# A change to a kernel

A Trainium2 kernel in raw Bass. Each change is traced through the code before it is run; then its result is given, and at the end why.

## The inputs

From the reference program:

~~~python
D_MODEL = 2048
BATCH = 1
SEQ = 256
DEPTH = 1
LRU_WIDTH = D_MODEL
LRU_HEADS = 16
LRU_HEAD_DIM = LRU_WIDTH // LRU_HEADS
CONV_W = 4
LRU_C = 8.0
HEAD_DIM = 128
N_Q_HEADS = 16
N_KV_HEADS = 4
GQA_GROUP = N_Q_HEADS // N_KV_HEADS
WINDOW = 128
ATTN_WIDTH = N_Q_HEADS * HEAD_DIM
KV_WIDTH = N_KV_HEADS * HEAD_DIM
N_BRANCHES = 2
C_IN = 2 * LRU_WIDTH + ATTN_WIDTH + 2 * KV_WIDTH + N_BRANCHES * D_MODEL
SPLITS = tuple(np.cumsum([LRU_WIDTH, LRU_WIDTH, ATTN_WIDTH, KV_WIDTH, KV_WIDTH]).tolist())
FFN_HIDDEN = int(math.ceil(8 * D_MODEL / 3 / 256) * 256)
N_MOD = 6
EPS = 1e-6
HYENA_WIDTH = 1024
CONV_WIDTH = 3
FILTER_EMB_DIM = 33
FILTER_HIDDEN = 64
DECAY_TARGET = 1e-2
FAST_DECAY_PCT = 0.3
SLOW_DECAY_PCT = 1.5
DECAY_SHIFT = 0.05
N_HEADS = 8
QK_NOPE_DIM = 128
QK_ROPE_DIM = 64
V_HEAD_DIM = 128
Q_LORA_RANK = 512
KV_LORA_RANK = 256
ROPE_THETA = 10000.0
Q_BLOCK = 128
ATTN_WIDTH_2 = N_HEADS * V_HEAD_DIM
MIX_WIDTH = HYENA_WIDTH + ATTN_WIDTH_2
D_FF = 5632
def setup_inputs(seed=0):
    out = dict(first_inputs(seed))
    for name, value in second_inputs(seed + 1).items():
        if name != "x":
            out[name + "_2"] = value
    return out
def setup_inputs(seed=0):
    import zlib
    import numpy as np
    out = dict(_drawn_inputs(seed))
    spreads = {}
    factors = {'norm1_g': 3.307,
     'b_in': 3.093,
     'conv_b': 3.752,
     'lru_ba': 8.0,
     'lru_bx': 8.0,
     'sinks': 6.008,
     'norm2_g': 3.456,
     'q_norm_gain_2': 7.015,
     'ffn_conv_b_2': 5.156,
     'filt_b1_2': 2.819}
    for name, (base, spread) in spreads.items():
        noise = np.random.default_rng([zlib.crc32(name.encode()), seed]).standard_normal(out[name].shape)
        drawn = base * np.exp(spread * noise) if base else spread * noise
        out[name] = __import__('jax').numpy.asarray(drawn.astype(out[name].dtype))
    for name, factor in factors.items():
        out[name] = (out[name] * factor).astype(out[name].dtype)
    return out
~~~

## The kernel

This version passes the check below. Parts that the changes do not touch are left out, as marked.

~~~python
from collections import defaultdict
from contextlib import ExitStack
import numpy as np
import concourse.bass as bass
import concourse.mybir as mybir
F32 = mybir.dt.float32
F32R = mybir.dt.float32r
ALU = mybir.AluOpType
ACT = mybir.ActivationFunctionType
AX = mybir.AxisListType
P = 128
S = 256
DM = 2048
KT = 16
NHID = 44
CHUNKS = [range(0, 16), range(16, 32), range(32, 44)]
HIDDEN = [range(c.start // 4, c.stop // 4) for c in CHUNKS]
EPS = 1e-6
RING = 6
USLOTS = 5
# ... lines 21 to 27 stand in the diff
for _name, _w in [("norm1_g", 16), ("b_in", 88), ("conv_w", 64), ("conv_b", 16), ("lru_ba", 16), ("lru_bx", 16),
                  ("lru_lambda", 16), ("norm2_g", 16), ("c", 16), ("ada_b", 96), ("sinks", 16),
                  ("pre_mix_gain_2", 16), ("hyena_conv_w_2", 72), ("hyena_conv_b_2", 24), ("hyena_bias_2", 8),
                  ("q_norm_gain_2", 4), ("kv_norm_gain_2", 2), ("hyena_out_gain_2", 8), ("attn_out_gain_2", 8),
                  ("pre_ffn_gain_2", 16), ("ffn_conv_w_2", 132), ("ffn_conv_b_2", 44), ("filt", 5)]:
    PV[_name] = _n
    _n += _w
NPV = _n
class Signal:
    def __init__(self, sem, by=1):
        self.sem, self.by, self.n, self.after = sem, by, 0, {}
    def __call__(self, *names):
        self.n += self.by
        for name in names:
            self.after[name] = self.n
        return self.sem, self.by
    def __getitem__(self, name):
        return self.sem, self.after.get(name, 0)
    def last(self):
        return self.sem, self.n
class Dry:
    def op(self, *a, **k):
        return self
    activation = tensor_tensor = scalar_tensor_tensor = tensor_scalar = tensor_copy = op
    reciprocal = tensor_reduce = memset = tensor_tensor_scan = matmul = transpose = op
    dma_start = then_inc = wait_ge = op
class Waits:
    def __init__(self, e):
        self.e, self.seen = e, {}
    def wait_ge(self, sem, v):
        if v > self.seen.get(id(sem), 0):
            self.e.wait_ge(sem, v)
            self.seen[id(sem)] = v
class Ring:
    def __init__(self, aps, home):
# ... lines 63 to 69 left out
class Background:
    def __init__(self):
        self.steps, self.first, self.second, self.width = 0, [], [], 2
    def later(self, g):
        self.second.append([g, self.steps])
    def step(self):
        self.steps += 1
        if self.first:
            if next(self.first[0], "end") == "end":
                self.first.pop(0)
            return
        for x in self.second[:self.width]:
            if self.steps - x[1] >= SPACE[self.width]:
                x[1] = self.steps
                if next(x[0], "end") == "end":
                    self.second.remove(x)
                return
    def drain(self):
        while self.first or self.second:
            self.step()
class Soon:
    def __init__(self):
        self.left = []
    def add(self, g):
        self.left.append(g)
    def step(self):
        self.left[:] = [g for g in self.left if next(g, "end") != "end"]
    def all(self):
        while self.left:
            self.step()
SPACE = {2: 2, 3: 3}
RAMPS = {"w_in": tuple(range(NU)), "w_up2": (0, NHID, 1, NHID + 1)}
ADA_PACE = ((72, 112, 150, 255, 284, 322), (0, 20, 45, 97, 97, 129))
def halves(tiles):
    return [(*tile, half) for tile in tiles for half in range(2)]
FIRST = halves([("w_in", i) for i in range(NU)])
SOONER = 2
WARM = (6, 12, 13)
LAG = 5
SMALL = 16
FRONT_ENTRIES = 4
def ring_plan():
    plan = []
    for kt in range(KT):
        units = [FIRST[2 * k + i] for k, at in SPLIT.items() if at == kt for i in range(2)]
        for n in range(FRONT_ENTRIES):
            plan.append(("first", kt, n))
            if n % 2 and units:
                plan.append(units.pop(0))
    w = [("w_in", o) for o in range(NU, 16)]
    w += [("w_in", 48 + o) for o in range(8)]
    w += [("w_in", 32 + o) for o in range(16)]
    w += [("w_in", 16 + o) for o in range(16)]
    for n in range(4):
        w += [("w_mix", 4 * n + i) for i in range(4)] + [("w_lru_out", 4 * n + i) for i in range(4)]
    w += [("w_mix", 16 + i) for i in range(16)]
    w += [("w_attn_out", i) for i in range(16)]
    w += [("w_o", o) for o in range(16)]
    base = 0
    for c in CHUNKS:
        for h in c[::4]:
            if h == 0:
                w += [("w_ffn_in", a + i) for i in range(4) for a in (0, NHID)]
            else:
                w += [("w_ffn_in", a + h + i) for a in (0, NHID) for i in range(4)]
        w += [("w_ffn_out", base + j) for j in range(len(c))]
        base += len(c)
    ada = halves([("ada", s, j) for s in range(4, 12) for j in range(8)])
    for n, item in enumerate(halves(w), 2 * NU):
        plan.append(item)
        while ada and np.interp(n, *ADA_PACE) > 128 - len(ada):
            plan.append(ada.pop(0))
    assert not ada
    first, plan = plan, []
    for j in range(8):
        plan += [("w_in2", 8 + j), ("w_in2", 16 + j)]
        if j == 1:
            plan += [("w_u2", i) for i in (1, 0, 2, 3, 4)]
    plan += [("w_in2", j) for j in range(8)]
    plan += [("w_out2", o) for o in range(16)]
    base = 0
    for c in CHUNKS:
        for h in c:
            plan += [("w_up2", h), ("w_up2", NHID + h)]
        plan += [("w_down2", base + j) for j in range(len(c))]
        base += len(c)
    return first + halves([("w_c2", j) for j in range(7)]) + halves(plan)
# ... lines 157 to 183 left out
def width(key):
    return MOVING.get(key[0], P)
# ... lines 186 to 190 left out
GROUPS = [[("u", o) for o in range(NU)], PAIR, [("gg", 0), ("gu", 0), ("gg", 1), ("gu", 1)]]
# ... lines 192 to 194 left out
    banks, before, half, half_before, holder, n, m, halves_of = {}, {}, {}, {}, [None] * 4, 0, 0, [None] * 2
# ... lines 196 to 204 left out
        for tb, i in enumerate(own):
# ... lines 206 to 212 left out
def units_of_gemms():
    begin, at = {}, 0
    for k, n in ORDER:
        n = -(-n // CK_TILES) * UNIT if k[0] == "ck" else n * width(k)
        begin[k] = [u for u in range(at // UNIT, (at + n - 1) // UNIT + 1) if at <= u * UNIT < at + n]
        at += n
    for g in GROUPS:
        begin[g[0]] = [u for k in g for u in begin[k]]
    assert at % UNIT == 0
    return begin, at // UNIT
BEGIN, NUNITS = units_of_gemms()
PLAN = ring_plan()
UNIT_OF = {}
_units = [u for u in range(NUNITS) if u not in RAW]
for _i, _k in enumerate(PLAN):
    if _k[0] not in ("ada", "first"):
        UNIT_OF[_i] = _units[len(UNIT_OF)]
assert len(UNIT_OF) == len(_units)
ADA_END = {k[1]: i for i, k in enumerate(PLAN) if k[0] == "ada"}
ADA_SUM = {}
for _s in range(4, 12):
    ADA_SUM.setdefault(max(UNIT_OF[i] for i in range(ADA_END[_s]) if i in UNIT_OF) + 1, []).append(_s)
EXTRA = BEGIN["wo", 3][4:]
def slots_in_turn():
    slot, before, last, n, u = {}, {}, [None] * USLOTS, 0, 0
    while u < NUNITS:
        if u in EXTRA:
            slot[u], before[u] = USLOTS + EXTRA.index(u), None
            u += 1
            continue
        both = [u, u + 1] if u in RAW else [u]
        for v in both:
            slot[v], before[v] = n % USLOTS, last[n % USLOTS]
        last[n % USLOTS] = both[-1]
        n, u = n + 1, both[-1] + 1
    return slot, before
SLOT, BEFORE = slots_in_turn()
def fed_until(u):
    more = max(0, min(len(EXTRA), u - (EXTRA[0] - USLOTS - 1)))
    v = min(u + USLOTS, NUNITS)
    while v < min(u + USLOTS + more, NUNITS) and (BEFORE[v] is None or BEFORE[v] < u):
        v += 1
    return v
FIRST_END = {k[1]: i for i, k in enumerate(PLAN) if k[0] == "first"}
# ... lines 257 to 263 stand in the diff
LAST = [GATED[4 * q + 3] for q in range(4)]
STEPS = LAST[3] + 8
def ramp_steps():
    out, begun, ready = [], 0, 0
    for j in range(KT):
        row = []
        while ready < min(j + 4, KT):
            if begun < KT:
                row.append(("begin", begun))
                begun += 1
            if begun > ready + 1 or begun == KT:
                row.append(("end", ready))
                ready += 1
        out.append(row)
    return out
RAMP_STEPS = ramp_steps()
def program(nc, d, out):
    with ExitStack() as ctx:
        _program(nc, d, out, ctx)
def _program(nc, d, out, ctx):
    def sb(name, shape, dt=F32):
        return ctx.enter_context(nc.sbuf_tensor(name, shape, dt))
    def overlay(*views):
        made = []
        for name, shape, dt in views[:-1]:
            with nc.sbuf_tensor(name, shape, dt) as t:
                made.append(t)
        return made + [sb(*views[-1])]
    def signal(name, by=1):
        s = Signal(ctx.enter_context(nc.semaphore("s_" + name)), by)
        signals.append(s)
        return s
    signals = []
    W = sb("W", [P, RING, 1024])
    WH, WHf = overlay(("WH", [P, USLOTS, UNIT], F32R), ("WHf", [P, USLOTS, UNIT], F32))
    WL, WLf = overlay(("WL", [P, USLOTS, UNIT], F32R), ("WLf", [P, USLOTS, UNIT], F32))
    WU = [x[:, i, :] for x in (WHf, WLf) for i in range(USLOTS)]
# ... lines 301 to 307 left out
    XA_, XAf = overlay(("XA", [P, KT, 512], F32R), ("XAf", [P, 8192], F32))
    XA = [XA_[:, k, :] for k in range(KT)]
    XB_, XBf = overlay(("XB", [P, KT, 512], F32R), ("XBf", [P, 8192], F32))
    XB = [XB_[:, k, :] for k in range(KT)]
    RES = sb("RES", [P, 2, DM])
    G1 = sb("G1", [P, KT, S])
# ... lines 314 to 341 left out
    def part(name, tb, n=0):
# ... lines 343 to 347 left out
    def scalars(name, kind):
        if kind == 0 and PARTS[name] == 1:
            c = 2 * sum(PARTS[k] for k in list(PARTS)[:list(PARTS).index(name)])
        else:
            c = 58 + 20 * kind + 2 * list(PARTS).index(name)
# ... lines 353 to 355 left out
    def total(name, tb=None):
        return by_half(scalars(name, 0), tb)
    def rooted(name, tb=None):
        return by_half(scalars(name, 1), tb)
    def inverse_of(name, tb=None):
        return by_half(scalars(name, 2), tb)
    def event_of(name, tb=None):
# ... lines 363 to 373 left out
    xt_ = [XAf[:, 512 * k + S:512 * k + 2 * S] for k in range(KT)]
# ... lines 375 to 401 left out
    idft_b = G2[:, 3072:4096].rearrange("p (a b f) -> p a b f", a=2, b=2)
    utok = G3[:, 0:2048].rearrange("p (b n) -> p b n", b=2)
    CI = [G3[:, 2048 + 264 * i:2048 + 264 * i + 258] for i in range(3)]
    CO = [G3[:, 2840 + S * i:2840 + S * (i + 1)] for i in range(2)]
    kpz = G3[:, 3352:3864].rearrange("p (a n) -> p a n", a=2)
    ST2 = [G3[:, 4120 + 8 * i:4128 + 8 * i] for i in range(3)]
    vt2 = ACC[:, :, :]
    prod = ACC[:, :, 0:512]
    QP = XBf[:, 3072:4096].rearrange("p (a n) -> p a n", a=4)
    cq = XBf[:, 4096:5120].rearrange("p (b n) -> p b n", b=2)
    ckp = XBf[:, 5120:5760].rearrange("p (b n) -> p b n", b=2)
    ck, pe = ckp[:, :, 0:S], ckp[:, :, S:320]
    pe2 = XBf[:, 5760:6016].rearrange("p (b r n) -> p b r n", b=2, r=2)
    rope = XBf[:, 6016:6272].rearrange("p (b a n) -> p b a n", b=2, a=2)
    qp = XBf[:, 6272:7296].rearrange("p (b n) -> p b n", b=2)
    qr = XBf[:, 7296:7808]
    PB2 = [XBf[:, 512 * i:512 * (i + 1)] for i in range(3)]
    PT2 = [XBf[:, 1536 + 512 * i:2048 + 512 * i] for i in range(3)]
    KF = XBf[:, 4096:8192].rearrange("p (a f n) -> p a f n", a=2, f=2)
    UF = XBf[:, 0:4096].rearrange("p (a f n) -> p a f n", a=2, f=2)
    INV2 = G3[:, 3352:3608]
    MXT = G1[:, :, :].rearrange("p a n -> p (a n)").rearrange("p (b n) -> p b n", b=2)
    CI2 = [G3[:, 264 * i:264 * i + 258] for i in range(3)]
    CO2 = [G3[:, 792 + S * i:792 + S * (i + 1)] for i in range(2)]
    FT = G2[:, :].rearrange("p (b n) -> p b n", b=2)
    GAIN = G3[:, 1304:3352]
    OUT = MXT
    kf_dram = nc.dram_tensor("kf", [P, 4096], F32, kind="Internal").ap()
    gate_dram = {g: nc.dram_tensor(g, [1, DM], F32, kind="Internal").ap() for g in GATE_ROWS}
    SCALE, SC2 = float(P) ** -0.5, float(192) ** -0.5
    ALLK = list(range(KT))
    JUNK, JUNK2, JUNK3 = G1[:, 0:2, :].rearrange("p a n -> p (a n)"), G2[:, 3584:4096], ACC[:, 0, 0:512]
    MIXK = [*range(8, 16), *range(8)]
    landed = [signal(f"ring{i}", 16) for i in range(RING)]
    first = [signal(f"first{i}", 16) for i in range(len(WU))]
# ... lines 437 to 442 stand in the diff
    turned = signal("pe_turn")
    summed = signal("pe_sum")
    lrp = signal("pe_lru")
    scp = signal("pe_score")
    ptp = signal("pe_turn_p")
    pvp = signal("pe_pv")
    ufp = signal("pe_spectrum")
    ivp = signal("pe_inverse")
    hi = signal("act_hi")
    eh = signal("act_half")
    sl = signal("act_small")
    cp = signal("act_turn")
    sqr = signal("act_square")
    rt = signal("act_root")
    ea = signal("act_gemm")
    eu = signal("act_u")
    hx = signal("act_h")
    xs = signal("act_xs")
    xh = signal("act_x_hi")
    lra = signal("act_lru")
    ta = signal("act_temp")
    fn = signal("act_func")
    exa = signal("act_exp")
    ptc = signal("act_copy_p")
    oc = signal("act_head_out")
    ufa = signal("act_spectrum")
    lo = signal("dve_lo")
    adv = signal("dve_ada")
    md = signal("dve_mod")
    sv = signal("dve_small")
    fv = signal("dve_filter")
    sqa = signal("dve_sum")
    iv = signal("dve_inv")
    tv = signal("dve_temp")
    xl = signal("dve_x_lo")
# ... lines 478 to 481 left out
    el = signal("dve_merge")
# ... lines 483 to 487 left out
        return PS[BANKS[key][i]][:, :]
    def half_of(key):
        return EV[HALF[key]]
    def chunk(n):
        return slice(512 * n, 512 * (n + 1))
    def freed(key, tb):
        if key in GROUPS[0]:
            return [eu[key]]
        if key[0] == "mx":
            return [ev[key] if tb else ev["mx half", key[1]], sqr["m", tb, key[1]]]
        if key[0] in ("wo", "fd"):
            return [rs[key, tb]]
        if key[0] in ("ml", "lo", "ma", "ao"):
            return [(ev if key[0] in ("ml", "ma") else el)[key, tb]]
        if key[0] in ("fg", "fu"):
            return [(fn if key[0] == "fg" else el)["f", key[1], tb]]
        return [(ea if key[0] in ("cq", "ck", "vn") else ev)[key]]
    def sync(e):
        w = Waits(e)
        e.dma_start(PVT[:, :], d["pv"]).then_inc(*loaded["pv"]("pv"))
        e.dma_start(IDN[:, :], d["ident"]).then_inc(*loaded["id"]("id"))
        e.dma_start(zT, d["zT"]).then_inc(*loaded["z"]("zT"))
        e.dma_start(w1, d["filt_w1_2"]).then_inc(*loaded["z"]("w1"))
        e.dma_start(w2, d["filt_w2"]).then_inc(*loaded["z"]("w2"))
        e.dma_start(w3, d["filt_w3"]).then_inc(*loaded["w3"]("w3"))
        for n, kind in enumerate(PLAN):
            if n == SOONER:
                e.dma_start(RES[:, :, :], d["x"]).then_inc(*loaded["x"]("x"))
                e.dma_start(win, d["window"]).then_inc(*loaded["win"]("win"))
                e.dma_start(CS, d["dft"]).then_inc(*loaded["cs"]("cs"))
            if n >= RING:
                m = n - RING
                w.wait_ge(*(lo[UNIT_OF[m]] if m in UNIT_OF else adv[m]))
            if kind[0] == "first":
                src = d["ada_first"][FRONT_ENTRIES * kind[1] + kind[2]]
            else:
# ... lines 524 to 529 stand in the diff
        for u in RAW:
            n = FIRST_BEGIN[u // 2]
            w.wait_ge(*landed[n % RING][n])
            if BEFORE[u] is not None:
                w.wait_ge(*mm["unit", BEFORE[u]])
            _, tile, half = FIRST[u]
            e.dma_start(WU[raw(u)], d["w_in"][tile][:, half * 1024:(half + 1) * 1024]).then_inc(*first[raw(u)](u))
        w.wait_ge(*landed[(START - 1) % RING][START - 1])
        w.wait_ge(*sl["kf", 7])
        e.dma_start(kf_dram, G1[:, :, :].rearrange("p a n -> p (a n)")).then_inc(*stored("kf"))
        w.wait_ge(*turned["x", 7])
        e.dma_start(lw, d["lru_w"]).then_inc(*loaded["lw"]("lw"))
        w.wait_ge(*flp["kf", 7])
        e.dma_start(mask, d["mask"]).then_inc(*loaded["mask"]("mask"))
        for n in range(6):
            if n >= 2:
                w.wait_ge(*ev[("ml", n - 2), 1])
            e.dma_start(MIXROW[:, n % 2, :], d["mixrow"][n]).then_inc(*loaded[f"mix{n % 2}"](n))
        def gate_row(g, row, name):
            w.wait_ge(*sl["gate", g])
            e.dma_start(gate_dram[g].rearrange("a (c p) -> c (a p)", p=P), GATE_T[g]).then_inc(*stored(g))
            w.wait_ge(*stored[g])
            e.dma_start(row, gate_dram[g].to_broadcast([P, DM])).then_inc(*loaded[name](name))
        w.wait_ge(*pvp["a", 15])
        gate_row("g1", ROW1, "row1")
        for n in (6, 7):
            w.wait_ge(*ev[("ma", n - 6), 1])
            e.dma_start(MIXROW[:, n % 2, :], d["mixrow"][n]).then_inc(*loaded[f"mix{n % 2}"](n))
        w.wait_ge(*rs[("wo", 3)])
        e.dma_start(GAINF, d["gain"][0]).then_inc(*loaded["gainf"]("gainf"))
        gate_row("g2", ROW2, "row2")
        w.wait_ge(*mm[("fd", 2, 3)])
        e.dma_start(rope, d["rope"]).then_inc(*loaded["rope"]("rope"))
        w.wait_ge(*stored["kf"])
        w.wait_ge(*cp["qp", 1])
        w.wait_ge(*mv["kp"])
        w.wait_ge(*mm[("qp", 0)])
        e.dma_start(XBf[:, 4096:8192], kf_dram).then_inc(*loaded["kf"]("kf"))
        w.wait_ge(*pvp["b", 7])
        e.dma_start(dft_b, d["dft"]).then_inc(*loaded["dft"]("dft"))
        e.dma_start(idft_b, d["idft"]).then_inc(*loaded["idft"]("idft"))
        w.wait_ge(*ufp[1, 1, 1])
# ... lines 572 to 581 stand in the diff
        bg = Background()
        misc, spare = Ring([x[:, :] for x in PS[3:7]], BANK), Ring([x[:, :] for x in PS[0:3]], BANK)
        done = {"column": 0}
        def mul(o, l, r, start, stop):
            return e.matmul(o, l, r, start=start, stop=stop, skip_group_check=True)
        def c_row():
            w.wait_ge(*sl["c"])
            w.wait_ge(*loaded["id"]["id"])
            for i in range(4):
                for j in range(4):
                    k = 4 * i + j
                    m = mul(CROW_BANKS[i][:, j * P:(j + 1) * P], SM[:, k:k + 1].to_broadcast([P, P]), IDN[:, :], j == 0, True)
                m.then_inc(*crp(i))
        def columns(n, last=False):
            u, c = divmod(done["column"], UNIT)
            done["column"] += n
            if c == 0:
                bg.step()
                if u in RAW:
                    w.wait_ge(*first[raw(u)][u])
                else:
                    w.wait_ge(*lo[u])
            elif c == LOWS and bg.width > 2:
                bg.step()
            if n == MOVING["ck"] and (last or c + 2 * n > UNIT):
                done["column"] = (u + 1) * UNIT
            ends = [("unit", u)] if done["column"] == (u + 1) * UNIT else []
            if u in RAW:
                return WU[raw(u)][:, c:c + n], None, ends
            return slot(u, False)[:, c:c + n], slot(u, True)[:, c:c + n], ends
        def pair(b, X, kt, whi, wlo, first=False, last=False, narrow_first=False):
            if narrow_first:
                mul(b[:, S:2 * S], wlo, X[kt][:, 0:S], False, False)
                return mul(b, whi, X[kt], False, last)
            mul(b, whi, X[kt], first, False)
# ... lines 617 to 635 left out
        def three(key, X, kt, tb, whi, wlo, first, last):
            b, t = bank_of(key, tb)[:, 0:width(key)], slice(tb * P, (tb + 1) * P)
            mul(b, X[kt][:, t], whi, first, False)
# ... lines 639 to 671 left out
        def moving_pair(keys, X, name, turn_half, make):
# ... lines 673 to 692 left out
            for k in range(EARLY, KT, EARLY):
                for key in keys:
                    for kt in range(k, k + EARLY):
                        w.wait_ge(*xl[name, kt])
                        last = kt == KT - 1
# ... lines 698 to 703 left out
                        if key == keys[0] and kt % 2 and kt + 3 < KT:
                            make("begin", kt + 3)
        def first_tiles(begin, end):
            for t in range(begin, end):
                kt, o = divmod(t, NU)
                b, begins, ends = bank_of(("u", o))[:, o % 2 * S:(o % 2 + 1) * S], t < NU and o % 2 == 0, kt == KT - 1
# ... lines 710 to 713 left out
                if kt in SPLIT:
# ... lines 715 to 722 left out
                names += [("h", kt)] if o == NU - 1 else []
                if names:
                    m.then_inc(*mm(*names))
        def group(keys, X, name, turn_half, make, row):
# ... lines 727 to 751 left out
            for kt in range(EARLY, KT - 2):
# ... lines 753 to 760 left out
            for what, i in RAMP_STEPS[KT - 2] + RAMP_STEPS[KT - 1]:
                make(what, i)
            for kt, key, whi, wlo, names in sorted(tiles((KT - 2, KT - 1)), key=lambda x: keys.index(x[1])):
                w.wait_ge(*xl[name, kt])
                last = kt == KT - 1
# ... lines 766 to 805 left out
        def filters():
            for n in range(4):
                ch, tb = divmod(n, 2)
                at = slice(tb * P, (tb + 1) * P)
# ... lines 810 to 814 left out
                mul(b, fs[:, 1, at], w3[:, chunk(ch)], True, True).then_inc(*flp(("s", n)))
# ... lines 816 to 818 left out
                mul(b, fs[:, 3, at], w3[:, chunk(ch)], True, True).then_inc(*flp(("d", n)))
# ... lines 820 to 855 left out
        for kind in FRONT:
            next(xt if kind == "x" else flt)
        for kind in LATER:
            next(xt if kind == "x" else flt)
        first_tiles(0, NU * KT)
# ... lines 861 to 874 left out
        bg.first.append(lru())
# ... lines 876 to 918 left out
        while bg.first:
# ... lines 920 to 922 left out
        def mg_turn(n):
            for j in range(2):
                b, old = misc.take(("mg", n, j), xl, ("mg", n, j))
                w.wait_ge(*old)
                w.wait_ge(*el["mg", n, 1])
# ... lines 928 to 954 left out
        def f_turn(c):
            for j in range(2):
                b, old = misc.take(("f", c, j), xl, ("f", c, j))
                w.wait_ge(*old)
                w.wait_ge(*el["f", c, 1])
# ... lines 960 to 970 left out
        for ci, ch in enumerate(CHUNKS):
# ... lines 972 to 979 left out
            for n in range(4):
                moving(("fd", ci, n), XB, list(range(len(ch))), ("f", ci),
                       fourth=(lambda: f_turn(HIDDEN[ci][-1])) if n == 0 else None)
                if ci == 2:
                    bg.first.append(first_out(n))
        moving(("cq", 0), XA, ALLK, "xn")
        moving(("ck", 0), XA, ALLK)
        while bg.first:
            bg.step()
        def row_of(name, signal=cp, until=None):
# ... lines 990 to 1124 left out
        for j in range(8):
# ... lines 1126 to 1132 left out
            for i in INVERSE.get(j, []):
# ... lines 1134 to 1157 left out
    def scalar(e):
# ... lines 1159 to 1164 left out
        def high(u):
            n = ENTRY[u]
            w.wait_ge(*landed[n % RING][n])
            w.wait_ge(*(mm["ao", 3] if u in EXTRA else mm["unit", BEFORE[u]]))
            copy(slot(u, False), W[:, n % RING, :]).then_inc(*hi(u))
        def boundary(u):
            bg.step()
            while fed[0] < fed_until(u):
                high(fed[0])
# ... lines 1174 to 1177 left out
        def units(key, ready=False, part=slice(None)):
# ... lines 1179 to 1184 left out
        def group(keys, make, first=0):
            for j in range(KT):
                for what, i in RAMP_STEPS[j]:
                    if i >= first:
# ... lines 1189 to 1213 left out
        def root(name, n, tb=None):
# ... lines 1215 to 1226 left out
        for i in range(4):
            w.wait_ge(*crp[i])
            copy(CROW[:, chunk(i)], CROW_BANKS[i][:, :]).then_inc(*sl(("crow", i)))
# ... lines 1230 to 1241 left out
            for n in range(8):
                ch, a, f = n // 4, n // 2 % 2, n % 2
                w.wait_ge(*flp["kf", n])
                copy(kf[:, a, f, ch * 512:(ch + 1) * 512], BANK["kf", n]).then_inc(*sl(("kf", n)))
                yield
        def x_turns():
            w.wait_ge(*loaded["x"]["x"])
            for tb in range(2):
                token_square("x", tb, 0, RES[:, tb, :], XS[:, tb, :])
            root("x", DM)
            w.wait_ge(*iv["x"])
            w.wait_ge(*sqr["x", 1, 0])
            for n in range(2):
                for tb in range(2):
                    c = slice(1024 * n, 1024 * (n + 1))
                    e.activation(XS[:, tb, c], RES[:, tb, c], ACT.Copy, scale=inverse_of("x", tb)).then_inc(
                        *xs(("x", n, tb)))
            yield
            for j in range(8):
                w.wait_ge(*turned["x", j])
                both = XAf[:, 1024 * j:1024 * (j + 1)].rearrange("p (k n) -> p k n", k=2)
                copy(both[:, :, S:2 * S], BANK["x", j].rearrange("p (k n) -> p k n", k=2)).then_inc(*cp(("x", j)))
                yield
        def h_made(i):
            w.wait_ge(*sv["sc1", i])
            w.wait_ge(*cp["x", i // 2])
            e.activation(xt_[i], xt_[i], ACT.Identity, scale=SC[:, i:i + 1], bias=MOD[:, 2 * i:2 * i + 1]).then_inc(*hx(i))
            w.wait_ge(*hx[i])
            copy(XA[i][:, 0:S], xt_[i]).then_inc(*xh(("h", i)))
        fed[0] = 2 * NU
        flt, xt = filters(), x_turns()
        next(xt)
        for kind in FRONT:
            next(xt if kind == "x" else flt)
        for kind in LATER:
# ... lines 1277 to 1286 stand in the diff
            fed[0] += 1
        for o in range(NU):
            if fed[0] - 2 * NU <= 8 * o // NU and fed[0] < 2 * NU + USLOTS:
                high(fed[0])
                fed[0] += 1
            w.wait_ge(*mm[("u", o | 1)])
            e.activation(UP[o][:, 3:3 + S], bank_of(("u", o))[:, o % 2 * S:(o % 2 + 1) * S], ACT.Identity,
                         bias=pv("b_in", o)).then_inc(*eu(("u", o)))
        def modulated(what, i):
            if what == "begin":
                w.wait_ge(*mm[("wo", 3)])
                w.wait_ge(*turned["h2", i // 2])
                src = BANK["h2", i // 2][:, i % 2 * S:(i % 2 + 1) * S]
                kw = {"scale": SC[:, i:i + 1], "bias": MOD[:, 48 + i:49 + i]}
                e.activation(XA[i][:, 0:S], src, ACT.Identity, **kw).then_inc(*xh(("h2", i)))
                w.wait_ge(*xl["h2", i - 4])
                e.activation(TEMP["h2", i], src, ACT.Identity, **kw).then_inc(*ta(("h2", i)))
        def lru():
            for t in range(STEPS):
                for h in range(16):
                    if t == GATED[h]:
                        q, c = h // 4, slice(h % 4 * S, (h % 4 + 1) * S)
                        R4, I4 = LS[:, 2 * (q % 2), :], LS[:, 2 * (q % 2) + 1, :]
                        w.wait_ge(*lrp[h])
                        if q >= 2:
                            w.wait_ge(*lrv["scan", 4 * q - 5])
                        e.activation(R4[:, c], BANK["lru", h][:, 0:S], ACT.Sigmoid, bias=pv("lru_ba", h))
                        e.activation(I4[:, c], BANK["lru", h][:, S:2 * S], ACT.Sigmoid,
                                     bias=pv("lru_bx", h)).then_inc(*lra(("gate", h)))
                for q in range(4):
                    R4, T4, A4 = LS[:, 2 * (q % 2), :], LS[:, 4, :], LS[:, 5, :]
                    if t == LAST[q] + 1:
                        w.wait_ge(*lra["gate", 4 * q + 3])
                        w.wait_ge(*sv["sp"])
                        if q >= 1:
# ... lines 1322 to 1341 left out
        bg.first.append(lru())
# ... lines 1343 to 1374 left out
        while bg.first:
            bg.step()
        for o in range(16):
# ... lines 1378 to 1382 left out
            soon.add(split(XB, o, t, "yl", el, ("gt", o)))
# ... lines 1384 to 1404 left out
        for n in range(4):
# ... lines 1406 to 1412 left out
            gate(("ma", n), n, GM[:, :, chunk(n)])
# ... lines 1414 to 1416 left out
        def later_square(name, i, acc, src, signal, event, scale=None):
# ... lines 1418 to 1426 left out
        def squares_of(name, n, key):
            w.wait_ge(*el["ao", 15])
            for tb in range(2):
                w.wait_ge(*rs[key, tb])
                token_square(name, tb, n, RES[:, tb, chunk(n)], JUNK)
# ... lines 1432 to 1453 left out
        w.wait_ge(*el["ao", 15])
        w.wait_ge(*rs[key, 0])
        token_square("r1", 0, 3, RES[:, 0, chunk(3)], JUNK)
# ... lines 1457 to 1461 left out
        token_square("r1", 1, 3, RES[:, 1, chunk(3)], JUNK)
# ... lines 1463 to 1465 left out
        for i, u in enumerate(BEGIN[PAIR[0]][:PAIR_STEPS]):
            if EARLY + i < KT:
                modulated("begin", EARLY + i)
            boundary(u)
        def first_out(n):
            for _ in squares_of("f", n, ("fd", 2, n)):
                yield
            for tb in range(2):
                w.wait_ge(*rs["gf", n, tb])
                token_square("g", tb, n, RES[:, tb, chunk(n)], JUNK)
# ... lines 1476 to 1550 left out
        def v_out(n):
            w.wait_ge(*mm[("vn", n)])
            w.wait_ge(*md[11])
            for tb in range(2):
                copy(vt2[:, tb, chunk(n)], bank_of(("vn", n), tb)).then_inc(
# ... lines 1556 to 1583 left out
        w.wait_ge(*stored["g2"])
# ... lines 1585 to 1630 left out
        for j in range(7):
# ... lines 1632 to 1643 left out
            for i in INVERSE.get(j, []):
# ... lines 1645 to 1682 left out
        def mixed_squares(n):
            for tb in range(2):
                token_square("h", tb, n, RES[:, tb, chunk(n)], JUNK3)
# ... lines 1686 to 1709 left out
        for ci, ch in enumerate(CHUNKS):
            for j, hh in enumerate(ch):
# ... lines 1712 to 1722 left out
                soon.add(split(XB, j, t, ("f2", ci), el, ("f2", hh)))
            for n in range(4):
                key = ("gd", ci, n)
                if key in BY_HALF:
# ... lines 1727 to 1729 left out
                    token_square("e", 0, n, FT[:, 0, chunk(n)], JUNK3)
# ... lines 1731 to 1734 left out
                    token_square("e", 1, n, FT[:, 1, chunk(n)], JUNK3)
# ... lines 1736 to 1738 left out
                if ci == 2:
                    for tb in range(2):
                        w.wait_ge(*ev["gd", 2, n] if tb else ev["gd half", n])
                        token_square("e", tb, n, FT[:, tb, chunk(n)], JUNK3)
        assert fed[0] == NUNITS
    def vector(e):
# ... lines 1745 to 1755 left out
        def entry(n):
            if n in UNIT_OF:
                u = UNIT_OF[n]
# ... lines 1759 to 1761 left out
            if PLAN[n][0] == "first":
                _, kt, i = PLAN[n]
                modulation(n, i % 2, (FRONT_ENTRIES * kt + i) % (2 * ADA_PARTS))
                return
            _, s, j, half = PLAN[n]
# ... lines 1767 to 1773 left out
        def feed(upto):
            while done["entry"] < len(PLAN):
                n = done["entry"]
                while n not in UNIT_OF:
                    n += 1
                if UNIT_OF[n] >= upto:
                    return
                for m in range(done["entry"], n + 1):
                    entry(m)
                done["entry"] = n + 1
# ... lines 1784 to 1790 left out
        def boundary(u):
            bg.step()
            for s in ADA_SUM.get(u, ()):
                mod_sum(s)
            feed(fed_until(u))
# ... lines 1796 to 1798 left out
        def units(key, ready=False, part=slice(None)):
# ... lines 1800 to 1805 left out
        def group(keys, make, first=0):
            for j in range(KT):
                for what, i in RAMP_STEPS[j]:
                    if i >= first:
# ... lines 1810 to 1826 left out
        def add_parts(name, tb=None):
# ... lines 1828 to 1830 left out
        def invert(name, tb=None):
# ... lines 1832 to 1876 left out
        def filters():
            for n in range(4):
# ... lines 1879 to 1881 left out
                tt(pq[:, 0, tb, chunk(ch)], BANK["ps", n], win[:, tb, chunk(ch)], ALU.mult).then_inc(*fv(("s", n)))
                w.wait_ge(*flp["d", n])
                tt(pq[:, 1, tb, chunk(ch)], BANK["pd", n], win[:, tb, chunk(ch)], ALU.mult).then_inc(*fv(("d", n)))
                yield
        def h_scale(kt):
            w.wait_ge(*adv[FIRST_END[kt]])
# ... lines 1888 to 1892 left out
            stt(SC[:, kt:kt + 1], MOD[:, 2 * kt + 1:2 * kt + 2], 1.0, pv("norm1_g", kt), ALU.add,
                ALU.mult).then_inc(*sv(("sc1", kt)))
        def h_low(i):
            w.wait_ge(*xh["h", i])
            if i not in SPLIT:
                w.wait_ge(*mm["h", i])
            tt(XA[i][:, S:2 * S], xt_[i], XA[i][:, 0:S].bitcast(F32), ALU.subtract).then_inc(*xl(("h", i)))
        for n, _ in enumerate(filters()):
            if n == 2:
                invert("x")
        def softplus():
            w.wait_ge(*sl["exp"])
            yield chain(ts(lp[2], lp[1], 2.0, None, ALU.add))
            yield chain(e.reciprocal(lp[2], lp[2]))
            yield chain(tt(lp[2], lp[1], lp[2], ALU.mult))
            yield chain(tt(lp[3], lp[2], lp[2], ALU.mult))
            yield chain(ts(lp[4], lp[3], 1.0 / 19, 1.0 / 17, ALU.mult, ALU.add))
            for k in (15, 13, 11, 9, 7, 5, 3, 1):
                yield chain(tt(lp[4], lp[4], lp[3], ALU.mult))
                yield chain(ts(lp[4], lp[4], 1.0 / k, None, ALU.add))
            yield chain(tt(lp[4], lp[4], lp[2], ALU.mult))
            yield chain(ts(lp[0], pv("lru_lambda", 0, 16), -1.0, 0.0, ALU.mult, ALU.max))
            yield chain(stt(lp[0], lp[4], 2.0, lp[0], ALU.mult, ALU.add))
            ts(SP, lp[0], 8.0, None, ALU.mult).then_inc(*sv())
            ts(SN, lp[0], -8.0, None, ALU.mult).then_inc(*sv("sp"))
        def up_edges():
            w.wait_ge(*flp["kf", 7])
            for h in range(16):
                e.memset(UP[h][:, 0:3], 0.0).then_inc(*sv(("up", h)))
                if h % 2:
                    yield
        def small_steps():
            yield from softplus()
            yield from up_edges()
        small = small_steps()
        for n in range(SOONER, START):
# ... lines 1929 to 1939 stand in the diff
        assert next(small, None) is None
        left = [i for i in range(KT - LAG, KT - 1) if i not in SPLIT]
        h_low(left[0])
        h_low(KT - 1)
        feed(2 * NU + 1)
        for n, i in enumerate(left[1:]):
            h_low(i)
            feed(2 * NU + 2 + n)
        feed(2 * NU + 4)
        def scale_of(g, first, name):
            w.wait_ge(*md[first // 8])
            w.wait_ge(*md[first // 8 + 1])
            stt(SC, MOD[:, first:first + 16], 1.0, pv(g, 0, 16), ALU.add, ALU.mult).then_inc(*sv(name))
        def conv4(h):
            s = UP[h]
            w.wait_ge(*(eu if h < NU else ev)["u", h])
            w.wait_ge(*sv["up", h])
            w.wait_ge(*stored["kf"])
            taps = [pv("conv_w", k * 16 + h) for k in range(4)]
            ts(Y[:, h, :], s[:, 0:S], taps[0], pv("conv_b", h), ALU.mult, ALU.add).then_inc(*cv())
            for k in range(1, 4):
                w.wait_ge(*cv.last())
                stt(Y[:, h, :], s[:, k:k + S], taps[k], Y[:, h, :],
                    ALU.mult, ALU.add).then_inc(*(cv(("u", h)) if k == 3 else cv()))
        def lru():
            for t in range(STEPS):
                for h in range(16):
                    if t == CONV[h]:
                        conv4(h)
                for q in range(4):
                    R4, I4, T4, A4 = LS[:, 2 * (q % 2), :], LS[:, 2 * (q % 2) + 1, :], LS[:, 4, :], LS[:, 5, :]
                    if t == LAST[q] + 2:
                        w.wait_ge(*lra["gate", 4 * q + 3])
                        tt(I4, I4, Y[:, 4 * q:4 * q + 4, :].rearrange("p a n -> p (a n)"), ALU.mult).then_inc(*lrv())
                    if t == LAST[q] + 3:
                        w.wait_ge(*lra["square", q])
                        stt(T4, R4, 1.0, T4, ALU.add, ALU.mult).then_inc(*lrv(("t4", q)))
                    if t == LAST[q] + 5:
                        w.wait_ge(*lra["sqrt", q])
                        w.wait_ge(*lrv.last())
                        tt(I4, T4, I4, ALU.mult).then_inc(*lrv())
                    if t == LAST[q] + 6:
# ... lines 1982 to 1988 left out
        bg.first.append(lru())
# ... lines 1990 to 2028 left out
        while bg.first:
# ... lines 2030 to 2035 left out
        for o in range(16):
# ... lines 2037 to 2041 left out
            tt(t, t, Y[:, o, :], ALU.mult).then_inc(*el(("gt", o)))
# ... lines 2043 to 2048 left out
        for n in range(4):
            units(("ml", n))
            w.wait_ge(*(el[("lo", n - 1), 1] if n else xl["yl", 15]))
# ... lines 2052 to 2054 left out
            for tb in range(2):
                w.wait_ge(*fn[("ml", n), tb])
                tt(M[:, tb, chunk(n)], FH[:, tb, :], bank_of(("lo", n), tb), ALU.mult).then_inc(*el((("lo", n), tb)))
        bg.drain()
        for n in range(4):
# ... lines 2060 to 2065 left out
            biased(("ma", n), 4 + n, GM[:, :, chunk(n)])
# ... lines 2067 to 2074 left out
        for n in range(4):
# ... lines 2076 to 2078 left out
            w.wait_ge(*(turned["mg", n - 1, 1] if n else el[("lo", 3), 1]))
            for tb in range(2):
                w.wait_ge(*fn[("ma", n), tb])
                tt(FH[:, tb, :], GM[:, tb, chunk(n)], bank_of(key, tb), ALU.mult).then_inc(*el((key, tb)))
            for tb in range(2):
                w.wait_ge(*el[key, tb])
                tt(FH[:, tb, :], FH[:, tb, :], M[:, tb, chunk(n)], ALU.add).then_inc(
                    *el(("mg", n, tb), *([("ao", 15)] if (n, tb) == (3, 1) else [])))
            soon.add(mg_low(n))
        def gated(key, n, row, tb):
            w.wait_ge(*(mm[key] if tb else mm[key, "half"]))
            b = bank_of(key, tb)
            tt(b, b, row[:, chunk(n)], ALU.mult).then_inc(*ev((key, "gated", tb)))
        def gated_in(key, n, tbs):
            w.wait_ge(*rs.last())
            for tb in tbs:
                w.wait_ge(*ev[key, "gated", tb])
                tt(RES[:, tb, chunk(n)], RES[:, tb, chunk(n)], bank_of(key, tb),
# ... lines 2097 to 2107 left out
        def share(n, tb):
            ts(XS[:, tb, chunk(n)], RES[:, tb, chunk(n)], inverse_of("r1", tb), None, ALU.mult).then_inc(
# ... lines 2110 to 2136 left out
        w.wait_ge(*el["ao", 15])
# ... lines 2138 to 2163 left out
        for i, u in enumerate(BEGIN[PAIR[0]]):
            if EARLY + i < KT:
# ... lines 2166 to 2168 left out
        def first_out(n):
            w.wait_ge(*loaded["gainf"]["gainf"])
            for tb in range(2):
                w.wait_ge(*sqr["f", tb, n])
                w.wait_ge(*rs.last())
                tt(RES[:, tb, chunk(n)], RES[:, tb, chunk(n)], GAINF[:, chunk(n)], ALU.mult).then_inc(*rs(("gf", n, tb)))
# ... lines 2175 to 2209 left out
        for ci, ch in enumerate(CHUNKS):
            for c in HIDDEN[ci]:
# ... lines 2212 to 2215 left out
                for tb in range(2):
                    w.wait_ge(*fn["f", c, tb])
                    tt(FH[:, tb, :], FH[:, tb, :], bank_of(("fu", c), tb), ALU.mult).then_inc(*el(("f", c, tb)))
# ... lines 2219 to 2335 left out
        for tb in range(2):
# ... lines 2337 to 2375 left out
        for j in range(7):
# ... lines 2377 to 2387 left out
            for i in INVERSE.get(j, []):
# ... lines 2389 to 2422 left out
        def mixed_gain(n, tb):
            w.wait_ge(*sqr["m", tb, n])
            tt(MXT[:, tb, chunk(n)], bank_of(("mx", n), tb), GAINM[:, chunk(n)],
               ALU.mult).then_inc(*ev(*([("mx", n)] if tb else [("mx half", n)])))
        def mixed_in(n, tbs=(0, 1)):
            w.wait_ge(*rs["x1", 1])
            for tb in tbs:
                w.wait_ge(*(ev["mx", n] if tb else ev["mx half", n]))
                stt(RES[:, tb, chunk(n)], MXT[:, tb, chunk(n)], inverse_of("m", tb), RES[:, tb, chunk(n)], ALU.mult,
# ... lines 2432 to 2478 left out
        def ffn_sum(ci, n, tb):
            key, c = ("gd", ci, n), chunk(n)
# ... lines 2481 to 2484 left out
        def ffn_gain(n, tbs=(0, 1)):
            w.wait_ge(*loaded["gain"]["gain"])
            w.wait_ge(*ev.last())
            for tb in tbs:
                tt(OUT[:, tb, chunk(n)], FT[:, tb, chunk(n)], GAIN[:, chunk(n)], ALU.mult).then_inc(*el(("gain", n, tb)))
        for ci, ch in enumerate(CHUNKS):
            for j, hh in enumerate(ch):
# ... lines 2492 to 2498 left out
                t2_, old = temps.take(("gu", hh), el, ("f2", hh))
# ... lines 2500 to 2502 left out
                tt(t2_, t2_, INV2, ALU.mult).then_inc(*el())
                w.wait_ge(*el.last())
                w.wait_ge(*fn["gg", hh])
                tt(t, t, t2_, ALU.mult).then_inc(*el(("f2", hh)))
# ... lines 2507 to 2517 left out
        for tb in range(2):
# ... lines 2519 to 2529 left out
            w.wait_ge(*el["gain", 3, tb])
            for n in range(4):
                stt(OUT[:, tb, chunk(n)], OUT[:, tb, chunk(n)], inverse_of("e", tb), RES[:, tb, chunk(n)], ALU.mult,
                    ALU.add).then_inc(*el(("out", n, tb)))
        assert done["entry"] == len(PLAN)
# ... lines 2535 to 2549 left out
ENTRY = {u: i for i, u in UNIT_OF.items()}
# ... lines 2551 to 2572 left out
def constants():
# ... lines 2574 to 2599 left out
    return {k: np.ascontiguousarray(v.astype(f32)) for k, v in out.items()}
# ... lines 2601 to 2604 left out
def layout(x):
    a = constants()
    cols = {}
    slabs = [DM * i + np.arange(P * kt, P * (kt + 1)) for kt in range(KT) for i in range(2)]
# ... lines 2609 to 2624 left out
    a["ada_first"] = np.ascontiguousarray(ada[:4096].reshape(2 * KT, P, 2, 1024).transpose(0, 2, 1, 3)).reshape(-1, P, 1024)
# ... lines 2626 to 2638 left out
    ck = np.concatenate([w[:, 3584:].reshape(KT, P, 320), np.zeros((2, P, 320), np.float32)])
# ... lines 2640 to 2656 left out
    for name, columns in RAMPS.items():
# ... lines 2658 to 2662 left out
def kernel(**inputs):
    import concourse.bacc as bacc
    from concourse.bass_utils import run_bass_kernel_spmd
    arrays = {f"in_{k}": v for k, v in layout({k: np.asarray(v) for k, v in inputs.items()}).items()}
    nc = bacc.Bacc("TRN2", target_bir_lowering=False, num_devices=1, dynamic_dma_scratch_size=8192)
    d = {}
    for name, a in arrays.items():
        d[name[3:]] = nc.dram_tensor(name, a.shape, mybir.dt.from_np(a.dtype), kind="ExternalInput").ap()
    out = nc.dram_tensor("out", (1, S, DM), F32, kind="ExternalOutput").ap()
# ... lines 2672 to 2674 left out
~~~

## The check

Each version is built for the chip and then run in the instruction-level simulator with its race detector on. The run must end, and the outputs must be finite and agree with the reference within bounds. A version can fail by a data race, a semaphore race, a deadlock, NaN or inf, wrong values, a read of memory that it has not written, or a refusal by the build. The simulator fills memory that was never written with NaN and refuses most reads of bytes that still belong to an earlier tile.

## Change 1, to the kernel above

~~~diff
--- before.py
+++ after.py
@@ -21,7 +21,7 @@
 UNIT = 1024
 LOWS = 640
 NU = 16
-SPLIT = {4: 4, 8: 7, 12: 11, 15: 14}
+SPLIT = {4: 4, 8: 7, 12: 11, 15: 15}
 RAW = [u for u in range(2 * NU) if u // 2 not in SPLIT]
 PV = {}
 _n = 0
@@ -257,7 +257,7 @@
 FIRST_BEGIN = {k[1]: i for i, k in enumerate(PLAN) if k[0] == "first" and k[2] == 0}
 ADA_PARTS = 16
 GATE_ROWS = {"g1": 32, "g2": 80}
-START = max(FIRST_END.values()) + 1
+START = max(i for i, u in UNIT_OF.items() if u < 2 * NU) + 1
 HEADS_OF = [(2 * n, 2 * n + 1, 8 + 2 * n, 9 + 2 * n) for n in range(4)]
 CONV = [1 + 9 * h // 4 for h in range(16)]
 GATED = [c + 4 for c in CONV]
@@ -437,6 +437,7 @@
     loaded = {k: signal("load_" + k, 16) for k in ("pv", "z", "w3", "cs", "win", "id", "x", "lw", "mask", "row1", "row2",
                                                    "gainf", "mix0", "mix1", "rope", "kf", "dft", "idft", "gainm", "gain")}
     stored = signal("store", 16)
+    sent = signal("store_second_half", 16)
     mm = signal("pe_gemm")
     crp = signal("pe_c_row")
     flp = signal("pe_filter")
@@ -524,6 +525,10 @@
                 src = d["ada"][kind[1] - 4, kind[2]] if kind[0] == "ada" else d[kind[0]][kind[1]]
                 src = src[:, kind[-1] * 1024:(kind[-1] + 1) * 1024]
             e.dma_start(W[:, n % RING, :], src).then_inc(*landed[n % RING](n))
+        for n in range(4):
+            w.wait_ge(*el["out", n, 1])
+            e.dma_start(out[:, 1, chunk(n)], OUT[:, 1, chunk(n)]).then_inc(*sent(n))
+        w.wait_ge(*sent.last())
     def pool(e):
         w = Waits(e)
         w.wait_ge(*loaded["cs"]["cs"])
@@ -572,10 +577,9 @@
         e.dma_start(GAINM, d["gain"][1]).then_inc(*loaded["gainm"]("gainm"))
         w.wait_ge(*ev[("mx", 3)])
         e.dma_start(GAIN, d["gain"][2]).then_inc(*loaded["gain"]("gain"))
-        for tb in range(2):
-            for n in range(4):
-                w.wait_ge(*el["out", n, tb])
-                e.dma_start(out[:, tb, chunk(n)], OUT[:, tb, chunk(n)]).then_inc(*stored(("out", tb, n)))
+        for n in range(4):
+            w.wait_ge(*el["out", n, 0])
+            e.dma_start(out[:, 0, chunk(n)], OUT[:, 0, chunk(n)]).then_inc(*stored(("out", n)))
         w.wait_ge(*stored.last())
     def tensor(e):
         w = Waits(e)
@@ -1277,10 +1281,12 @@
             next(xt if kind == "x" else flt)
         for i in range(KT):
             for k, at in SPLIT.items():
-                if at == i:
+                if at == i < KT - 1:
                     high(2 * k)
                     high(2 * k + 1)
             h_made(i)
+        high(2 * KT - 2)
+        high(2 * KT - 1)
         assert next(flt, None) is None and next(xt, None) is None
         for u in range(2 * NU, 2 * NU + 3):
             high(u)
@@ -1929,11 +1935,11 @@
             entry(n)
             if n >= SMALL:
                 next(small, None)
-            if n == FIRST_END.get(PLAN[n][1]):
-                kt = PLAN[n][1]
+            kind, kt, i = PLAN[n]
+            if kind == "first" and i == 0 and kt - 1 in SPLIT:
+                h_low(kt - 1)
+            if n == FIRST_END.get(kt):
                 h_scale(kt)
-                if kt - 1 in SPLIT:
-                    h_low(kt - 1)
                 if kt >= LAG and kt - LAG not in SPLIT:
                     h_low(kt - LAG)
         done["entry"] = START
~~~

### Trace

1. The diff, in order.
 - `SPLIT` alters `15: 14` to `15: 15`. This moves units 30 and 31 (tile 15 of `w_in`, both halves) within `PLAN`.
 - `START` is now the last plan index of a unit below 32, plus one.
 - A new semaphore `sent` counts by 16.
 - `sync` gains four stores of `OUT[:, 1, ...]`, each after `el["out", n, 1]`, at the end of its program.
 - `pool` keeps only the four stores of `OUT[:, 0, ...]`.
 - The scalar front loop skips the `high` calls for `at == 15`. `high(30)` and `high(31)` now follow `h_made(15)`.
 - The vector front loop calls `h_low(kt - 1)` at the first entry of the next slab, instead of after that slab's `h_scale`. It unpacks `PLAN[n]` into three names.

2. The plan by hand. Each `kt` gives four `("first", kt, n)` entries, and a pending unit follows n = 1 and n = 3.
 - Slabs 0 to 3 take indices 0 to 15.
 - Slab 4 is 16, 17, unit 8 at 18, 19, 20, unit 9 at 21.
 - Slabs 5 and 6 take 22 to 29. Slab 7 is 30 to 35, with units 16 and 17 at 32 and 35.
 - Slabs 8, 9 and 10 take 36 to 47. Slab 11 is 48 to 53, with units 24 and 25.
 - Slabs 12, 13 and 14 take 54 to 65.
 - Slab 15 is: first 0 at 66, first 1 at 67, unit 30 at 68, first 2 at 69, first 3 at 70, unit 31 at 71.
 
 So `FIRST_END[15]` = 70, and `START` = 72 under the new expression. The old layout also gave 72, because its last "first" entry stood at 71. The new expression is needed, since the old one would give 71 and leave unit 31 outside the loop. `UNIT_OF` still pairs in rising order 8, 9, 16, 17, 24, 25, 30, 31.

3. The unpacking `kind, kt, i = PLAN[n]`. Could a tuple have another length? For n from 2 to 71 the entries are `("first", kt, n)` or `("w_in", tile, half)`, all of length three. For a unit entry `kt` is the tile. At n = 68 that is 15, and `FIRST_END.get(15)` is 70, so no spurious `h_scale` runs. At n = 71 it is also 70. That closes it.

4. The earlier `h_low`. It runs at kt = 5, 9 and 13, at n = 22, 40 and 58. Does it wait for an `xh` whose own source comes later on the vector queue?
 - `h_low(4)` at 22 needs `xh["h", 4]`. `h_made(4)` waits `sv["sc1", 4]`, raised by `h_scale(4)` at n = 20. Scalar runs `high(8)` and `high(9)` first; entry 21 can land once entry 15 is freed, and that is already traced. `BEFORE[9]` is unit 1, so `mm["unit", 1]` needs slab 0 on the tensor engine, a RAW slab with no vector low part.
 - `h_low(8)` at 40 needs `h_scale(8)` at 39, and `high(16)`, `high(17)` with units 8 and 9 spent. Those come from slab 4, whose low half was done at 22.
 - `h_low(12)` at 58 needs `h_scale(12)` at 57.
 
 All three sources precede their waits.

5. The last slab, scalar side. The loop now reads `if at == i < KT - 1`, so for i = 15 the chain 15 == 15 < 15 is false. Scalar's order is `h_made(13)`, `h_made(14)`, `h_made(15)`, then `high(30)`, `high(31)`. The first line of `h_made(15)` is `w.wait_ge(*sv["sc1", i])`. Only `high` raises `hi(u)` for units 30 and 31: `copy(slot(u, False), W[:, n % RING, :]).then_inc(*hi(u))`.

6. The last slab, vector side. `sv(("sc1", 15))` is raised in `h_scale(15)`, called where `n == FIRST_END.get(kt)`, thus at n = 70 after `entry(70)`. Before that the loop issues `entry(68)`, and 68 is in `UNIT_OF` as unit 30. Does `entry(68)` need `hi[30]`? Its body (three lines) is left out. Its result is the `WL` half, signalled by `lo(30)` (`dve_lo`). That half is what rounding leaves of the weight, so it must read the `WH` slot that the scalar engine writes in `high(30)`, and the engines share no order but semaphores. `split` and `h_low` show the same form: the low part waits for the high part and subtracts it. A version without that wait would read a stale `WH` slot, a race in the passing kernel. So `entry(68)` waits on `hi[30]`.

7. The cycle, followed. Scalar stands in `h_made(15)` until vector passes n = 70. Vector stands at n = 68 until scalar executes `high(30)`, which is behind `h_made(15)`. The Trainium skill's PSUM page says the ScalarE and VectorE queues are strict FIFO, so neither can take the later instruction first.

 Could the count of `sv` already be met by something else? `sv` is one counter, and its value for ("sc1", 15) includes every vector increment before it. By n = 68 vector has not issued that one, and the numbers for names are fixed by program order. Small steps supply increments too, but those are counted in the same order: the 24 yields of `softplus` and the eight of `up_edges` are used up by n = 48, so none is left to fill the gap. The wait stays unmet.

 In the old layout units 30 and 31 stood at 64 and 67, and scalar took `high(30)` and `high(31)` before `h_made(14)`. Then `entry(64)` found its source without needing any later scale. The move of the calls removes that order.

8. Others held. Ring entry 68 needs entry 62 freed, already done, so DMA is not the blocker. Tensor waits at slab 15, and `sync` waits for the ring, both as consequences. For the output stores, `stored` on pool and `sent` on sync are separate semaphores with distinct destination halves; each waits for `el["out", n, tb]` and for its own last count at the end. The DMA page asks for full counts of 16 per transfer, which `last()` gives. That hunk closes.

9. Weighing. The plan, the unpacking, the earlier `h_low` and the split stores all close. The circular wait between `entry(68)` and `h_made(15)` arises on every schedule, early in the run and before any output. The forecast is that scalar and vector wait on each other for ever.

Verdict before the run: it deadlocks (chance of passing: 4 in 100).

### Result

The version deadlocked.

~~~text
DeadlockException: Deadlock detected!
simulate(): machine quiescent with 19 timeline(s) still parked — deadlock:
  core 0 I-11701: parked on SemWait { wait: SyncWait { sync_type: semaphore, id: 176, ant_name: Some("s_dve_gemm"), wait_mode: sem_ge_imm, wait_value: Some(42), wait_reg: None }, receive_overhead_ns: 8 }
  core 0 I-12267: parked on SemWait { wait: SyncWait { sync_type: semaphore, id: 167, ant_name: Some("s_dve_lo"), wait_mode: sem_ge_imm, wait_value: Some(7), wait_reg: None }, receive_overhead_ns: 12 }
  core 0 I-204: parked on SemWait { wait: SyncWait { sync_type: semaphore, id: 167, ant_name: Some("s_dve_lo"), wait_mode: sem_ge_imm, wait_value: Some(7), wait_reg: None }, receive_overhead_ns: 0 }
  core 0 I-2358: parked on SemWait { wait: SyncWait { sync_type: semaphore, id: 170, ant_name: Some("s_dve_small"), wait_mode: sem_ge_imm, wait_value: Some(61), wait_reg: None }, receive_overhead_ns: 8 }
  core 0 I-6785: parked on SemWait { wait: SyncWait { sync_type: semaphore, id: 149, ant_name: Some("s_act_hi"), wait_mode: sem_ge_imm, wait_value: Some(7), wait_reg: None }, receive_overhead_ns: 7 }
[cut]
~~~

## Trying a fix

Step 7 found this cycle. `s_act_hi` >= 7 is vector's wait in `entry(68)`: unit 30 is the seventh split unit. `s_dve_small` >= 61 is scalar's in `h_made(15)`. Both `s_dve_lo` >= 7 waits follow from `lo(30)`. A repair must put `high(30)` before `h_made(15)`; `high(31)` may stay behind it.

~~~diff
--- before.py
+++ after.py
@@ -1285,6 +1285,7 @@
                     high(2 * k)
                     high(2 * k + 1)
+            if i == KT - 1:
+                high(2 * KT - 2)
             h_made(i)
-        high(2 * KT - 2)
         high(2 * KT - 1)
         assert next(flt, None) is None and next(xt, None) is None
~~~

`high(30)` now needs entry 68 landed and the slot of unit 23 spent, neither of which needs slab 15. Vector then reaches `h_scale(15)` at 70, scalar passes `h_made(15)`, and `high(31)`, whose slot waits for unit 24, serves `entry(71)`. No count or space total changes. The risk is a later fault the early stop hid, in the left-out slab 15 matmuls or the split stores; both look sound, so a pass is likely. Chance of passing: 88 in 100.

The patched version passed the check.

The run confirms that moving `high(2 * KT - 2)` ahead of `h_made(15)` cures the fault; the patched version was not run on a chip. The order it adds is needed while `entry(68)` precedes `h_scale(15)`. The "must" of the try is too strict: a repair could instead have vector issue `entry(68)` after `h_scale(15)`. It gives up only the deferral of unit 30's copy; `high(31)` stays behind, since `entry(71)` follows `h_scale(15)`. The earlier `h_low` and the split stores passed with the rest, but no run tested either alone.

## Why change 1 failed

The rule comes from the code and from the Trainium skill's PSUM page, which makes the ScalarE and VectorE queues strict FIFO: each engine stops at its first unmet wait, so a copy must not be queued behind a step whose signal comes after the copy's own consumer. Before the change, both last copies stood ahead of `h_made(14)`, right behind `h_made(13)`, and the `h_scale(13)` that `h_made(13)` needs came before either low part.

A chip would hang too (not run): the cycle needs only in-order queues and semaphores.

The trace in hindsight. The forecast of a deadlock was right, and step 7 decided it. One claim in step 2 is false: the new `START` expression is not needed, since with the old one `feed(2 * NU + 1)` would still emit unit 31, at index 71, after the loop and the calls `h_low(11)` and `h_low(15)`. The forecast does not rest on that claim.

Step 6 rested on the left-out body of `entry`; the wait on `s_act_hi` supports its inference. It also cites `split`, whose body is left out; of the two, only `h_low` is shown to have that form. The small-step count in step 7 holds: 24 plus 8 yields use n = 16 to 47.

The deadlock left open whether the earlier `h_low` and the split stores were sound. The patched version keeps both and passes.

To carry over. When one engine's copy is moved behind a step that waits on a second engine, check that the second engine, in its own queue order, raises that signal before the first instruction that waits for the copy.
